# A change to a kernel

A Trainium2 kernel in Tile. Each change is traced through the code before it is run; then its result is given, and at the end why.

## The inputs

From the reference program:

~~~python
D_MODEL = 2048
BATCH = 1
SEQ = 256
DEPTH = 2
HEAD_DIM = 128
ROPE_THETA = 10000.0
NORM_EPS = 1e-6
Q_BLOCK = 128
GATHER_Q_BLOCK = 64
MLA_HEADS = 8
MLA_Q_RANK = 512
MLA_KV_RANK = 256
MLA_NOPE = 128
MLA_ROPE = 64
MLA_V = 128
DSA_HEADS = 8
IDX_HEADS = 16
IDX_DIM = 64
DSA_TOPK_MAX = 256
MOBA_HEADS = 8
MOBA_BLOCK = 256
MOBA_TOPK = 3
MOBA_Q_BLOCK = 32
DIL_HEADS = 8
DIL_PATTERNS = ((128, 1), (512, 4), (2048, 16))
D_FF = 4 * D_MODEL
EVEN_SPLITS = (MLA_Q_RANK, MLA_KV_RANK, MLA_ROPE, DSA_HEADS * HEAD_DIM, DSA_HEADS * HEAD_DIM, DSA_HEADS * HEAD_DIM, IDX_HEADS * IDX_DIM, IDX_DIM, IDX_HEADS)
EVEN_IN = sum(EVEN_SPLITS)
EVEN_OUT = MLA_HEADS * MLA_V + DSA_HEADS * HEAD_DIM
ODD_SPLITS = (MOBA_HEADS * HEAD_DIM,) * 3 + (DIL_HEADS * HEAD_DIM,) * 3
ODD_IN = sum(ODD_SPLITS)
ODD_OUT = (MOBA_HEADS + DIL_HEADS) * HEAD_DIM
N_EVEN = (DEPTH + 1) // 2
N_ODD = DEPTH // 2
kernel_name = 'hybrid_mla_dsa_moba_dilated'
_drawn_inputs = setup_inputs
def setup_inputs(seed: int = 0) -> dict:
    key = jax.random.key(seed)
    ks = jax.random.split(key, 14)
    def nrm(k, shape, fan_in):
        return jax.random.normal(k, shape, jnp.float32) * fan_in ** -0.5
    def gain(k, shape):
        return 1.0 + 0.02 * jax.random.normal(k, shape, jnp.float32)
    return {
        'x': jax.random.normal(ks[0], (BATCH, SEQ, D_MODEL), jnp.float32),
        'ln_mix': gain(ks[1], (DEPTH, D_MODEL)),
        'ln_mlp': gain(ks[2], (DEPTH, D_MODEL)),
        'ln_final': gain(ks[3], (D_MODEL,)),
        'e_w_in': nrm(ks[4], (N_EVEN, D_MODEL, EVEN_IN), D_MODEL),
        'e_g_q': gain(ks[5], (N_EVEN, MLA_Q_RANK)),
        'e_g_kv': gain(ks[6], (N_EVEN, MLA_KV_RANK)),
        'e_w_uq': nrm(ks[7], (N_EVEN, MLA_Q_RANK, MLA_HEADS * (MLA_NOPE + MLA_ROPE)), MLA_Q_RANK),
        'e_w_ukv': nrm(ks[8], (N_EVEN, MLA_KV_RANK, MLA_HEADS * (MLA_NOPE + MLA_V)), MLA_KV_RANK),
        'e_w_out': nrm(ks[9], (N_EVEN, EVEN_OUT, D_MODEL), EVEN_OUT),
        'o_w_in': nrm(ks[10], (N_ODD, D_MODEL, ODD_IN), D_MODEL),
        'o_w_out': nrm(ks[11], (N_ODD, ODD_OUT, D_MODEL), ODD_OUT),
        'mlp_w1': nrm(ks[12], (DEPTH, D_MODEL, D_FF), D_MODEL),
        'mlp_w2': nrm(ks[13], (DEPTH, D_FF, D_MODEL), D_FF),
    }
def setup_inputs(seed=0):
    import zlib
    import numpy as np
    out = dict(_drawn_inputs(seed))
    spreads = {}
    factors = {'ln_final': 25.655,
     'e_g_q': 8.0,
     'e_g_kv': 8.0,
     'ln_mlp': 8.0,
     'o_w_in': 8.0,
     'o_w_out': 8.0}
    for name, (base, spread) in spreads.items():
        noise = np.random.default_rng([zlib.crc32(name.encode()), seed]).standard_normal(out[name].shape)
        drawn = base * np.exp(spread * noise) if base else spread * noise
        out[name] = jnp.asarray(drawn.astype(out[name].dtype))
    for name, factor in factors.items():
        out[name] = (out[name] * factor).astype(out[name].dtype)
    return out
~~~

## The kernel

This version passes the check below. Parts that the changes do not touch are left out, as marked.

~~~python
# ... lines 1 to 7 stand in the diff
from concourse import mybir
from concourse._compat import with_exitstack
F32 = mybir.dt.float32
F32R = mybir.dt.float32r
I32 = mybir.dt.int32
AF = mybir.ActivationFunctionType
ALU = mybir.AluOpType
AX = mybir.AxisListType
PSUM = bass.MemoryType.PSUM
P = 128
S = 256
D = 2048
NT = S // P
KT = D // P
FF = 4 * D
HD = 128
NEG = -1.0e30
# ... lines 25 to 30 left out
KEYS = P + S
NG = 4 * KT + 6
CONSTS = (("ident", 128), ("cosT", S), ("sinT", S), ("cc64", 128), ("ss64", 128), ("causal", KEYS), ("dil", KEYS))
def shape_constants():
# ... lines 35 to 41 left out
    causal = np.where(k <= q, 0.0, NEG)
    n = np.zeros((S, S))
    for window, dil in ((128, 1), (512, 4), (2048, 16)):
        n += ((q - k) >= 0) & ((q - k) <= window) & ((q - k) % dil == 0)
    dilated = np.where(n > 0, np.log(np.maximum(n, 1.0)) / SC128, NEG)
    both = lambda a: np.concatenate([a[:P, :P], a[P:]], 1)
    c128, s128 = rope(128)
    c64, s64 = rope(64)
    rows = lambda a, b: np.concatenate([np.concatenate([a[:P], b[:P]], 1), np.concatenate([a[P:], b[P:]], 1)], 1)
    parts = [np.eye(P), np.concatenate([c128, c128], 1).T, np.concatenate([s128, -s128], 1).T, rows(c64, c64), rows(-s64, s64),
             both(causal), both(dilated)]
    return np.concatenate([a.astype(np.float32) for a in parts], 1)
@with_exitstack
def decoder_trunk(ctx, tc, const, x_in, ln_mix, ln_mlp, ln_final, e_w_in, e_g_q, e_g_kv, e_w_uq, e_w_ukv, e_w_out,
                  o_w_in, o_w_out, mlp_w1, mlp_w2, out):
    nc = tc.nc
    cpool = ctx.enter_context(tc.tile_pool(name="cpool", bufs=1))
    wpool = ctx.enter_context(tc.tile_pool(name="wpool", bufs=1))
    small = ctx.enter_context(tc.tile_pool(name="small", bufs=1))
    acc = ctx.enter_context(tc.tile_pool(name="acc", bufs=4, space=PSUM))
    ptr = ctx.enter_context(tc.tile_pool(name="ptr", bufs=2, space=PSUM))
    psc = ctx.enter_context(tc.tile_pool(name="psc", bufs=2, space=PSUM))
    uid = [0]
# ... lines 65 to 76 stand in the diff
    gains = cpool.tile([P, NG], F32, name="gains")
    xv = x_in[0].rearrange("(t p) d -> p t d", p=P)
    def load_x(a, b):
        nc.sync.dma_start(x[:, :, a:b], xv[:, :, a:b])
    load_x(0, 256)
    nc.sync.dma_start(ident, const[:, :P])
    warm = small.tile([P, 1], F32, name="warm")
    nc.vector.memset(warm, 0.0)
    nc.scalar.activation(warm, warm, AF.Exp)
    pend = deque()
    def tick(rate=1):
        for _ in range(min(rate, len(pend))):
            pend.popleft()()
    def idle(n):
        pend.extend([lambda: None] * n)
    def flush():
        tick(len(pend))
    slots = {"T4": 5, "v4": 2, "tk": 3}
    def take(pool, tag, shape, bufs, dt=F32):
        while slots[tag] == 0:
            pend.popleft()()
        slots[tag] -= 1
# ... lines 99 to 149 stand in the diff
        def rows(self, k0, n):
            ah, al = self.act
            wh, wl = self.w.get(k0, n)
            for kk in range(n):
                k = k0 + kk
# ... lines 155 to 184 stand in the diff
        v = small.tile([P, n], F32, name=nm("v"), tag="rs_v", bufs=2)
        nc.vector.tensor_scalar(v, ss, 1.0 / mean_over, EPS, op0=ALU.mult, op1=ALU.add)
        inverse_root(y, v, n)
    def inverse_root(y, v, n):
        b = small.tile([P, n], I32, name=nm("b"), tag="rs_b", bufs=2)
        t = small.tile([P, n], F32, name=nm("t"), tag="rs_t", bufs=2)
        nc.vector.tensor_scalar(b, v.bitcast(I32), 1, None, op0=ALU.logical_shift_right)
        nc.vector.tensor_scalar(y.bitcast(I32), b, -1.0, 1597463007.0, op0=ALU.mult, op1=ALU.add)
        for _ in range(3):
            nc.vector.scalar_tensor_tensor(t, y, -0.5, y, op0=ALU.mult, op1=ALU.mult)
            nc.vector.tensor_mul(t, t, v)
            nc.vector.scalar_tensor_tensor(y, t, 1.5, y, op0=ALU.add, op1=ALU.mult)
    def sumsq(dst, src):
        junk = wpool.tile([P, 512], F32, name=nm("junk"), tag="junk", bufs=1)
        nc.scalar.activation(junk[:, : src.shape[-1]], src, AF.Square, accum_out=dst)
    def scaled_transpose(src, gain, dst_h, dst_l):
        def part(k0):
            pt = ptr.tile([P, 2, S], F32, name=nm("pt"), tag="pt")
            for j in range(2):
                for t in range(NT):
                    transposed(pt[:, j, t * P : t * P + P], src(t, k0 + j))
            for j in range(2):
                k = k0 + j
                nc.scalar.activation(dst_h[:, k, :], pt[:, j, :], AF.Copy, scale=gain[:, k : k + 1])
                nc.vector.scalar_tensor_tensor(dst_l[:, k, :], pt[:, j, :], gain[:, k : k + 1], dst_h[:, k, :].bitcast(F32),
                                               op0=ALU.mult, op1=ALU.subtract)
        return [partial(part, k0) for k0 in range(0, dst_h.shape[1], 2)]
    def norm_block(i, n, ss, late=False):
# ... lines 213 to 217 left out
        parts = scaled_transpose(lambda t, k: x[:, t, n * 512 + k * P : n * 512 + (k + 1) * P],
                                gains[:, i * KT + 4 * n : i * KT + 4 * n + 4], xh[:, 4 * n : 4 * n + 4, :], xl[:, 4 * n : 4 * n + 4, :])
        return parts + [square] if late else parts
    def new_ss(n=4):
        return small.tile([P, NT, n], F32, name=nm("ss"))
    def finish_norm(ss):
        tot = small.tile([P, NT], F32, name=nm("tot"), tag="tot", bufs=2)
        r = small.tile([P, NT], F32, name=nm("r"))
        nc.vector.tensor_reduce(tot, ss, axis=AX.X, op=ALU.add)
        rsqrt(r, tot, NT, D)
        return r
    def rope(dst, src, nh, hd, t, r):
# ... lines 230 to 237 stand in the diff
        nc.vector.scalar_tensor_tensor(b[:, :, :h], v[:, :, h:], r, bc(ss[:, :h]), op0=ALU.mult, op1=ALU.mult)
        nc.vector.scalar_tensor_tensor(b[:, :, h:], v[:, :, :h], r, bc(ss[:, h:]), op0=ALU.mult, op1=ALU.mult)
        nc.vector.tensor_add(dst.rearrange("p (n d) -> p n d", d=hd), a, b)
    def rope_tables(pool, r):
        tab = pool.tile([P, 2, S], F32, name=nm("tab"))
        pend.append(partial(fill_tables, tab, r))
        return tab
    def fill_tables(tab, r):
        ones = wpool.tile([P, P], F32, name=nm("ones"), tag="junk", bufs=1)
# ... lines 247 to 253 stand in the diff
        nc.vector.tensor_mul(tab[:, 1, :], pd[:, :S], C["sinT"])
    def heads(pool, src, tab, rate=1):
        o = [bank((P, 2, S)) for _ in range(2)]
        w = Weights([src], KT)
        for i in range(KT // 2):
            wh, wl = w.get(2 * i, 2)
            for f in range(4):
                fs = slice(f * P, f * P + P)
                for kk in range(2):
                    k = 2 * i + kk
                    mm(o[f // 2][:, f % 2, :], (wh[:, kk, fs], wl[:, kk, fs]), (xh[:, k, :], xl[:, k, :]),
                       k == 0 and f % 2 == 0, k == KT - 1, skip_group_check=True)
            tick(rate)
# ... lines 267 to 274 stand in the diff
            nc.vector.tensor_mul(b[H:], o[j][:H], two(tab[:H, 1, :]))
            nc.vector.tensor_add(dst[:, 2 * j : 2 * j + 2, :], a, b)
        return dst
    def attend(pool, scores, bias, scale, values, oh, ol, o0, done):
        pr, po = {}, {}
        def weigh(h):
            ps = psc.tile([P, 512], F32, name=nm("ps"), tag="ps")
            mx = small.tile([P, 2], F32, name=nm("mx"), tag="mx", bufs=4)
            sm = pool.tile([P, KEYS], F32, name=nm("sm"), tag="sm", bufs=3)
            su = small.tile([P, 2], F32, name=nm("su"), tag="su", bufs=4)
            for t, (a, n) in enumerate(SPAN):
                scores(h, ps[:, a : a + n], t)
            for t, (a, n) in enumerate(SPAN):
# ... lines 288 to 304 left out
        def mix(h):
# ... lines 306 to 309 left out
            if h % 2:
                hi, lo = oh[:, o0 + h - 1 : o0 + h + 1, :], ol[:, o0 + h - 1 : o0 + h + 1, :]
# ... lines 312 to 315 left out
        def part(i):
            if 0 <= i - 3 < 4:
                mix(i - 3)
            if 0 <= i - 2 < 4:
                turn(i - 2)
            if i < 4:
                weigh(i)
        return [partial(part, i) for i in range(7)]
    def plain_transpose(tok, dst, done=None):
        def part(k0):
            n = min(2, nk - k0)
            pt = ptr.tile([P, 2, S], F32, name=nm("pt"), tag="pt")
            for j in range(n):
                for t in range(NT):
                    transposed(pt[:, j, t * P : t * P + P], tok[t][:, (k0 + j) * P : (k0 + j + 1) * P])
            dst(k0, n, pt[:, :n, :])
            if done and k0 + n == nk:
                done()
        nk = tok[0].shape[1] // P
# ... lines 335 to 337 left out
        nc.vector.tensor_tensor(lo, src, hi.bitcast(F32), op=ALU.subtract)
    def rotated(pool, o, hd, r, width=512):
# ... lines 340 to 345 left out
    def split_rows(pool, o, hd, r):
        tok = rotated(pool, o, hd, r)
        hi, lo = (take(pool, "T4", [P, 4, S], 5, F32R) for _ in range(2))
# ... lines 349 to 360 left out
        def f(h, o, t):
            nc.tensor.matmul(o, q[:, h, t * P : t * P + P], k[:, h, : SPAN[t][1]], start=True, stop=True)
# ... lines 363 to 366 left out
    def project_out(oT, w, ss, i):
        def finish(n, o):
# ... lines 369 to 371 left out
            pend.extend(norm_block(i, n, ss))
        cols = [w[:, n * 512 : n * 512 + 512] for n in range(4)]
        g = [TokenGemm(oT, KT, [cols[n]]) for n in range(2)]
        for n in range(2):
            for j in range(6):
                g[n].step(j)
                tick()
        flush()
        for n in range(2):
            for j in range(6, 8):
                g[n].step(j)
            finish(n, g[n].o)
# ... lines 384 to 390 stand in the diff
            nc.sync.dma_start(rows[n : n + g.shape[0], :], g)
            n += g.shape[0]
        pg = psc.tile([P, 512], F32, name=nm("pg"), tag="ps")
        transposed(pg[:, :n], rows[:n, :])
        nc.vector.tensor_copy(gains[:, at : at + n], pg[:, :n])
    def even_mixer(ss):
# ... lines 397 to 406 stand in the diff
            load_x(256, 512)
            parts[0][0]()
            g.rows(0, 1)
            g.w.load()
            parts[0][1]()
            g.rows(1, 1)
            load_x(512, 1024)
            g.w.load()
            parts[1][0]()
            g.step(1)
            parts[1][1]()
            load_x(1024, 1536)
            g.step(2)
            parts[0][2]()
            parts[2][0]()
            g.step(3)
            parts[2][1]()
            load_x(1536, 2048)
# ... lines 425 to 431 stand in the diff
                parts[n][2]()
            g.step(6)
            g.step(7)
            r = finish_norm(ss)
            tab = rope_tables(pool, r)
            cq = take(pool, "v4", [P, NT, 512], 2)
            s2 = small.tile([P, 2, NT], F32, name="s2")
            r2 = small.tile([P, 2, NT], F32, name="r2")
            for t in range(NT):
                nc.vector.tensor_scalar_mul(cq[:, t, :], g.o[t], r[:, t : t + 1])
                sumsq(s2[:, 0, t : t + 1], cq[:, t, :])
            rsqrt(r2[:, 0, :], s2[:, 0, :], NT, 512)
# ... lines 444 to 453 left out
            kk = [take(pool, "tk", [P, 2, 2, 128], 3) for _ in range(NT)]
# ... lines 455 to 476 left out
            def index_score(t, hp):
                n = SPAN[t][1]
                ps = psc.tile([P, 2, S], F32, name=nm("pi"), tag="ps")
# ... lines 480 to 489 left out
            def choose(t, i):
                a, n = SPAN[t]
                causal = C["causal"][:, a : a + n]
# ... lines 493 to 497 left out
                if i == TOPK // 8 - 1:
                    nc.vector.tensor_scalar(work[t], work[t], -2.0e38, NEG, op0=ALU.is_gt, op1=ALU.mult)
                    nc.vector.tensor_tensor(work[t], work[t], causal, op=ALU.min)
            for j in range(2):
                qi.append(split_rows(pool, gemm_tok(act, KT, [w[:, 3904 + j * 512 : 4416 + j * 512]]), 64, r))
            for hp in range(8):
                for t in range(NT):
                    pend.append(partial(index_score, t, hp))
            pend.append(lambda: give("T4", 4))
            for i in range(TOPK // 8):
                for t in range(NT):
                    pend.append(partial(choose, t, i))
            def latent_q(g):
# ... lines 511 to 517 stand in the diff
                    wl4 = wl[:, 0, :].rearrange("p (h c) -> p h c", c=192)
                    for h in range(4):
                        mm(pn[h // 2][:, h % 2, :], (wh4[:, h, :128], wl4[:, h, :128]), (cqh[:, k, :], cql[:, k, :]),
                           k == 0 and h % 2 == 0, k == 3, skip_group_check=True)
                    for t in range(NT):
                        c = slice(t * P, t * P + P)
                        mm(pe[:, t, :].rearrange("p (h c) -> p h c", c=64), (cqh[:, k, c], cql[:, k, c]),
                           (wh4[:, :, 128:], wl4[:, :, 128:]), k == 0 and t == 0, k == 3, skip_group_check=True)
                    tick()
                qn = take(pool, "T4", [P, 4, S], 5)
                for j in range(2):
                    nc.scalar.copy(qn[:, 2 * j : 2 * j + 2, :], pn[j])
                tok = rotated(pool, [pe[:, t, :] for t in range(NT)], 64, None, 256)
                qp = []
                def turn():
                    qp.append(pool.tile([P, 2, S], F32, name=nm("qp"), tag="qp", bufs=1))
                    for p in plain_transpose([tk[:, :256] for tk in tok], lambda k0, n, src: nc.scalar.copy(qp[0], src), lambda: give("tk", 2)):
                        p()
                pend.append(turn)
                return qn, qp
            def latent_kv(g):
# ... lines 539 to 545 stand in the diff
                        c = slice(t * P, t * P + P)
                        mm(pv[t].rearrange("p (h c) -> p h c", c=128), (ckh[:, k, c], ckl[:, k, c]),
                           [h[:, :, 128:] for h in wts[k]], k == 0, k == 1)
                tick()
                for k in range(2):
                    for h in range(4):
                        mm(pk[h // 2][:, h % 2, :], [a[:, h, :128] for a in wts[k]], (ckh[:, k, :], ckl[:, k, :]),
                           k == 0 and h % 2 == 0, k == 1, skip_group_check=True)
                tick()
                kn = take(pool, "T4", [P, 4, S], 5)
                for j in range(2):
                    nc.scalar.copy(kn[:, 2 * j : 2 * j + 2, :], pk[j])
# ... lines 558 to 560 left out
            for g in range(2):
# ... lines 562 to 569 left out
                pend.extend(attend(pool, scores, C["causal"], SCMLA, lambda h, t, v=vl: v[:, t, h * HD : (h + 1) * HD], oh, ol, 4 * g, heads_done))
                k = heads(pool, dsa_cols(1, g), tab, 2)
                pend.extend(attend(pool, dot128(q, k), dsa, SC128, lambda h, t, v=v: v[:, t, h * HD : (h + 1) * HD], oh, ol, 8 + 4 * g, heads_done))
            ss = new_ss()
            project_out((oh, ol), e_w_out[0], ss, 2)
        return ss
    def odd_mixer(ss):
# ... lines 577 to 586 stand in the diff
                    c0 = m * 3072 + g * 512
                    q = heads(pool, w[:, c0 : c0 + 512], tab)
                    k = heads(pool, w[:, c0 + 1024 : c0 + 1536], tab)
                    v = value_rows(pool, gemm_tok(act, KT, [w[:, c0 + 2048 : c0 + 2560]]), r)
                    pend.extend(attend(pool, dot128(q, k), C["dil"] if m else C["causal"], SC128,
                                       lambda h, t, v=v: v[:, t, h * HD : (h + 1) * HD], oh, ol, 8 * m + 4 * g, heads_done))
            ss = new_ss()
            project_out((oh, ol), o_w_out[0], ss, 3)
# ... lines 595 to 676 stand in the diff
        nc.vector.tensor_tensor_reduce(junk[:, : cs.stop - cs.start], x[:, t, cs], x[:, t, cs], 1.0 / D, pre[:, t : t + 1],
                                       op0=ALU.mult, op1=ALU.add, accum_out=v)
        inverse_root(r, v, 1)
        xt = x[:, t, :]
        nc.vector.tensor_scalar_mul(xt[:, :512], xt[:, :512], r)
# ... lines 682 to 688 stand in the diff
_INS = ["x", "ln_mix", "ln_mlp", "ln_final", "e_w_in", "e_g_q", "e_g_kv", "e_w_uq", "e_w_ukv", "e_w_out", "o_w_in",
        "o_w_out", "mlp_w1", "mlp_w2"]
def build(shapes):
    import concourse.bacc as _bacc
    nc = _bacc.Bacc("TRN2", target_bir_lowering=False, num_devices=1)
    args = [nc.dram_tensor(f"in_{n}_dram", list(s), F32, kind="ExternalInput").ap() for n, s in shapes.items()]
    args.append(nc.dram_tensor("out_0_dram", [1, S, D], F32, kind="ExternalOutput").ap())
    with tile.TileContext(nc, schedule_with_timeline_sim=True) as tc:
        decoder_trunk(tc, *args)
    return nc
def kernel(**inputs):
    from concourse.bass_utils import run_bass_kernel_spmd as _run
# ... lines 701 to 706 left out
~~~

## The check

Each version is built for the chip and then run in the instruction-level simulator with its race detector on. The run must end, and the outputs must be finite and agree with the reference within bounds. A version can fail by a data race, a semaphore race, a deadlock, NaN or inf, wrong values, a read of memory that it has not written, or a refusal by the build. The simulator fills memory that was never written with NaN and refuses most reads of bytes that still belong to an earlier tile. Tile gives a tile its slot at its first write; tiles of one tag take their slots in the order in which the code first writes them, while other ready work may be reordered; a deadlock over slots is found when the kernel is built.

## Change 1, to the kernel above

~~~diff
--- before.py
+++ after.py
@@ -1,7 +1,6 @@
 from collections import deque
 from contextlib import ExitStack
 from functools import partial
-from itertools import count
 import numpy as np
 import concourse.bass as bass
 import concourse.tile as tile
@@ -65,12 +64,22 @@
     def nm(s):
         uid[0] += 1
         return f"{s}_{uid[0]}"
-    cst = cpool.tile([P, sum(n for _, n in CONSTS)], F32, name="cst")
-    C, at = {}, 0
-    for name, n in CONSTS:
-        C[name] = cst[:, at : at + n]
-        at += n
-    ident = C["ident"]
+    ident = cpool.tile([P, P], F32, name="ident")
+    C, mix = {}, []
+    def load_constants(pool, names):
+        at, n = {}, 0
+        for name, w in CONSTS:
+            at[name] = n
+            n += w
+        t = pool.tile([P, sum(dict(CONSTS)[name] for name in names)], F32, name=nm("cst"))
+        n = begin = 0
+        for i, name in enumerate(names):
+            w = dict(CONSTS)[name]
+            C[name] = t[:, n : n + w]
+            n += w
+            if i + 1 == len(names) or at[names[i + 1]] != at[name] + w:
+                nc.sync.dma_start(t[:, begin:n], const[:, at[name] + w - (n - begin) : at[name] + w])
+                begin = n
     x = cpool.tile([P, NT, D], F32, name="x")
     xx = cpool.tile([P, KT, 2, S], F32R, name="xx")
     xh, xl = xx[:, :, 0, :], xx[:, :, 1, :]
@@ -99,51 +108,50 @@
         return pool.tile(shape, dt, name=nm(tag), tag=tag, bufs=bufs)
     def give(tag, n=1):
         slots[tag] += n
+    def raw_tile(n=1024):
+        return wpool.tile([P, 1024], F32, name=nm("raw"), tag="raw", bufs=6)[:, :n]
+    def half_tiles(n=1024):
+        return [wpool.tile([P, 1024], F32R, name=nm(h), tag=h, bufs=3)[:, :n] for h in ("wh", "wl")]
+    def split(hi, lo, raw, on=nc.vector):
+        nc.scalar.copy(hi, raw)
+        on.tensor_tensor(lo, raw, hi.bitcast(F32), op=ALU.subtract)
     class Weights:
         def __init__(self, srcs, nk, loads=None):
             self.srcs, self.width = srcs, sum(s.shape[-1] for s in srcs)
-            self.loads = deque(loads or [(k, min(4, nk - k)) for k in range(0, nk, 4)])
+            self.loads = deque(loads or [(k, 2) for k in range(0, nk, 2)])
             self.raw = deque()
-        def flat(self, tag, dt, n, bufs, size):
-            t = wpool.tile([P, size], dt, name=nm(tag), tag=tag, bufs=bufs)
-            return t[:, : n * self.width].rearrange("p (k n) -> p k n", n=self.width)
         def load(self):
             at, n = self.loads.popleft()
-            raw = self.flat("raw", F32, n, 3, 2048)
+            raw = raw_tile(n * self.width).rearrange("p (k n) -> p k n", n=self.width)
             c = 0
             for s in self.srcs:
                 w = s.shape[-1]
                 nc.sync.dma_start(raw[:, :, c : c + w], s[at * P : (at + n) * P, :].rearrange("(k p) n -> p k n", p=P))
                 c += w
             self.raw.append((at, n, raw))
-        def get(self, k, n, into=None):
+        def get(self, k, n):
             if not self.raw:
                 self.load()
-            at, m, raw = self.raw[0]
-            raw = raw[:, k - at : k - at + n, :]
-            if k + n == at + m:
-                self.raw.popleft()
-            hi, lo = into or (self.flat("wh", F32R, n, 3, 1024), self.flat("wl", F32R, n, 3, 1024))
-            nc.scalar.copy(hi, raw)
-            nc.vector.tensor_tensor(lo, raw, hi.bitcast(F32), op=ALU.subtract)
-            return hi, lo
+            assert self.raw[0][:2] == (k, n)
+            raw = self.raw.popleft()[2]
+            halves = [h.rearrange("p (k n) -> p k n", n=self.width) for h in half_tiles(n * self.width)]
+            split(*halves, raw)
+            return halves
     def mm(o, a, b, first, last, **kw):
         ah, al = a
         bh, bl = b
         nc.tensor.matmul(o, ah, bh, start=first, stop=False, **kw)
         nc.tensor.matmul(o, ah, bl, start=False, stop=False, **kw)
         nc.tensor.matmul(o, al, bh, start=False, stop=last, **kw)
-    turns = count()
-    def bank(shape=(P, 512), wide=False):
-        if wide and next(turns) % 6 >= 4:
-            return psc.tile(list(shape), F32, name=nm("acc"), tag="ps")
-        return acc.tile(list(shape), F32, name=nm("acc"), tag="acc")
+    def bank(shape=(P, 512), of=acc):
+        tag = {acc: "acc", ptr: "pt", psc: "ps"}[of]
+        return of.tile(list(shape), F32, name=nm("bank"), tag=tag)
     class TokenGemm:
-        def __init__(self, act, nk, srcs, wide=False, loads=None):
+        def __init__(self, act, nk, srcs, loads=None):
             self.act, self.nk = act, nk
             self.w = Weights(srcs, nk, loads)
             self.width = self.w.width
-            self.o = [bank(wide=wide) for _ in range(NT)]
+            self.o = [bank() for _ in range(NT)]
             self.steps = nk // 2
         def step(self, i):
             self.rows(2 * i, 2)
@@ -155,30 +163,12 @@
                 for t in range(NT):
                     c = slice(t * P, t * P + P)
                     mm(self.o[t][:, : self.width], (ah[:, k, c], al[:, k, c]), (wh[:, kk, :], wl[:, kk, :]), k == 0, k == self.nk - 1)
-    def gemm_tok(act, nk, srcs, rate=1, wide=False):
-        g = TokenGemm(act, nk, srcs, wide)
+    def gemm_tok(act, nk, srcs, rate=1):
+        g = TokenGemm(act, nk, srcs)
         for i in range(g.steps):
             g.step(i)
             tick(rate)
         return g.o
-    class FeatGemm:
-        def __init__(self, src, wide=False):
-            self.w = Weights([src], KT)
-            self.o = [bank((P, 2, S), wide) for _ in range(4)]
-            self.steps = KT // 2
-        def step(self, i):
-            wh, wl = self.w.get(2 * i, 2)
-            for f in range(4):
-                fs = slice(f * P, f * P + P)
-                for kk in range(2):
-                    k = 2 * i + kk
-                    nc.tensor.matmul(self.o[f], wh[:, kk, fs], xx[:, k], start=k == 0, stop=False, skip_group_check=True)
-                    nc.tensor.matmul(self.o[f][:, 0, :], wl[:, kk, fs], xx[:, k, 0], start=False, stop=k == KT - 1, skip_group_check=True)
-        def run(self):
-            for i in range(self.steps):
-                self.step(i)
-                tick()
-            return self.o
     def transposed(o, src):
         nc.tensor.transpose(o, src, ident[: src.shape[0], : src.shape[0]])
     def rsqrt(y, ss, n, mean_over):
@@ -230,8 +220,8 @@
         cc = C["cc64"][:, t * hd : t * hd + hd]
         ss = C["ss64"][:, t * hd : t * hd + hd]
         h = hd // 2
-        a = wpool.tile([P, 512], F32, name=nm("ra"), tag="ra", bufs=1)[:, : nh * hd].rearrange("p (n d) -> p n d", d=hd)
-        b = wpool.tile([P, 512], F32, name=nm("rb"), tag="rb", bufs=1)[:, : nh * hd].rearrange("p (n d) -> p n d", d=hd)
+        a = mix[-1].tile([P, 512], F32, name=nm("ra"), tag="ra", bufs=1)[:, : nh * hd].rearrange("p (n d) -> p n d", d=hd)
+        b = mix[-1].tile([P, 512], F32, name=nm("rb"), tag="rb", bufs=1)[:, : nh * hd].rearrange("p (n d) -> p n d", d=hd)
         v = src.rearrange("p (n d) -> p n d", d=hd)
         bc = lambda c: c.unsqueeze(1).to_broadcast([P, nh, c.shape[-1]])
         nc.vector.scalar_tensor_tensor(a, v, r, bc(cc), op0=ALU.mult, op1=ALU.mult)
@@ -247,7 +237,7 @@
         nc.vector.memset(ones, 1.0)
         pd = psc.tile([P, 512], F32, name=nm("pd"), tag="ps")
         for t in range(NT):
-            diag = wpool.tile([P, P], F32, name=nm("diag"), tag=("ra", "rb")[t], bufs=1)
+            diag = mix[-1].tile([P, P], F32, name=nm("diag"), tag=("ra", "rb")[t], bufs=1)
             nc.vector.tensor_scalar_mul(diag, ident, r[:, t : t + 1])
             nc.tensor.matmul(pd[:, t * P : t * P + P], ones, diag, start=True, stop=True)
         nc.vector.tensor_mul(tab[:, 0, :], pd[:, :S], C["cosT"])
@@ -267,8 +257,8 @@
         dst = take(pool, "T4", [P, 4, S], 5)
         H = HD // 2
         for j in range(2):
-            a = wpool.tile([P, 2, S], F32, name=nm("ra"), tag="ra", bufs=1)
-            b = wpool.tile([P, 2, S], F32, name=nm("rb"), tag="rb", bufs=1)
+            a = mix[-1].tile([P, 2, S], F32, name=nm("ra"), tag="ra", bufs=1)
+            b = mix[-1].tile([P, 2, S], F32, name=nm("rb"), tag="rb", bufs=1)
             two = lambda tb: tb.unsqueeze(1).to_broadcast([tb.shape[0], 2, S])
             nc.vector.tensor_mul(a, o[j], two(tab[:, 0, :]))
             nc.vector.tensor_mul(b[:H], o[j][H:], two(tab[H:, 1, :]))
@@ -384,7 +374,7 @@
         for n in range(2, 4):
             finish(n, gemm_tok(oT, KT, [cols[n]]))
     def load_gains(at, gs):
-        rows = wpool.tile([P, P], F32, name=nm("rows"), tag="ra", bufs=1)
+        rows = mix[-1].tile([P, P], F32, name=nm("rows"), tag="ra", bufs=1)
         n = 0
         for g in gs:
             g = g.rearrange("l (k p) -> (l k) p", p=P)
@@ -397,10 +387,11 @@
         w = e_w_in[0]
         with ExitStack() as st:
             pool = st.enter_context(tc.tile_pool(name="even", bufs=1))
+            mix.append(pool)
             oh = pool.tile([P, KT, S], F32R, name="oh")
             ol = pool.tile([P, KT, S], F32R, name="ol")
             act = (xh, xl)
-            g = TokenGemm(act, KT, [w[:, 0:512]], loads=[(0, 1), (1, 1), (2, 2)] + [(k, 4) for k in range(4, KT, 4)])
+            g = TokenGemm(act, KT, [w[:, 0:512]], loads=[(0, 1), (1, 1)] + [(k, 2) for k in range(2, KT, 2)])
             parts = [norm_block(0, n, ss, True) for n in range(4)]
             g.w.load()
             load_gains(0, [ln_mix])
@@ -425,7 +416,7 @@
             g.step(4)
             parts[3][0]()
             load_gains(2 * KT, [ln_mlp, e_g_q, e_g_kv])
-            nc.sync.dma_start(cst[:, P:], const[:, P:])
+            load_constants(pool, ("cosT", "sinT", "cc64", "ss64", "causal"))
             g.step(5)
             parts[3][1]()
             for n in range(1, 4):
@@ -511,7 +502,7 @@
                 wq = e_w_uq[0][:, g * 768 : (g + 1) * 768]
                 pn = [bank((P, 2, S)) for _ in range(2)]
                 pe = bank((P, NT, S))
-                wts = Weights([wq], 4, [(0, 2), (2, 2)])
+                wts = Weights([wq], 4, [(k, 1) for k in range(4)])
                 for k in range(4):
                     wh, wl = wts.get(k, 1)
                     wh4 = wh[:, 0, :].rearrange("p (h c) -> p h c", c=192)
@@ -539,7 +530,7 @@
                 wkv = e_w_ukv[0][:, g * 1024 : (g + 1) * 1024]
                 pv = [bank() for _ in range(2)]
                 pk = [bank((P, 2, S)) for _ in range(2)]
-                src, wts = Weights([wkv], 2), []
+                src, wts = Weights([wkv], 2, [(0, 1), (1, 1)]), []
                 for k in range(2):
                     wts.append([h[:, 0, :].rearrange("p (h c) -> p h c", c=256) for h in src.get(k, 1)])
                     for t in range(NT):
@@ -577,10 +568,12 @@
         w = o_w_in[0]
         with ExitStack() as st:
             pool = st.enter_context(tc.tile_pool(name="odd", bufs=1))
+            mix.append(pool)
             oh = pool.tile([P, KT, S], F32R, name="oh2")
             ol = pool.tile([P, KT, S], F32R, name="ol2")
             act = (xh, xl)
             r = finish_norm(ss)
+            load_constants(pool, ("cosT", "sinT", "causal", "dil"))
             tab = rope_tables(pool, r)
             for m in range(2):
                 for g in range(2):
@@ -595,82 +588,268 @@
         return ss
     def mlp(layer, ss, done, tail=None):
         w1, w2 = mlp_w1[layer], mlp_w2[layer]
-        NCH = 4
+        CHUNKS = (2, 3, 3, 3, 3, 2)
         with ExitStack() as st:
             pool = st.enter_context(tc.tile_pool(name=f"mlp{layer}", bufs=1))
-            def halves():
-                return (pool.tile([P, 16, S], F32R, name=nm("hh"), tag="hh", bufs=2),
-                        pool.tile([P, 16, S], F32R, name=nm("hl"), tag="hl", bufs=2))
-            def up(c):
-                hh, hl = halves()
-                for n in range(4):
-                    c0 = c * 2048 + n * 512
-                    o = FeatGemm(w1[:, c0 : c0 + 512], True).run()
-                    for j in range(0, 4, 2):
-                        f = slice(n * 4 + j, n * 4 + j + 2)
-                        both = pool.tile([P, 2, 2, S], F32, name=nm("both"), tag="both", bufs=2)
-                        a = pool.tile([P, 2, S], F32, name=nm("a"), tag="a", bufs=2)
-                        for i in range(2):
-                            nc.scalar.copy(both[:, i], o[j + i])
-                        nc.vector.tensor_add(a, both[:, :, 0, :], both[:, :, 1, :])
-                        nc.vector.scalar_tensor_tensor(a, a, 0.0, a, op0=ALU.max, op1=ALU.mult)
-                        nc.scalar.copy(hh[:, f, :], a)
-                        nc.vector.tensor_tensor(hl[:, f, :], a, hh[:, f, :].bitcast(F32), op=ALU.subtract)
-                return hh, hl
+            st.enter_context(tc.manual_schedule())
+            later = deque()
+            rr = small.tile([P, NT], F32, name=nm("rr"))
+            def rows(src, k):
+                return src[k * P : (k + 2) * P, :].rearrange("(k p) n -> p k n", p=P)
+            def wide_tiles(n):
+                return [pool.tile([P, 1792], F32R, name=nm(h), tag=h, bufs=2)[:, :n] for h in ("sh", "sl")]
+            class Step:
+                def load(self):
+                    self.raw = raw_tile()
+                    nc.sync.dma_start(self.raw.rearrange("p (k n) -> p k n", k=2), self.src)
+                def nothing(self):
+                    pass
+                sums = more_sums = split = product = end = nothing
+            def combine(t, a):
+                return [lambda: nc.vector.tensor_tensor(t[:, :, 0:2], a[:, :, 0:1].to_broadcast([P, 2, 2, 128]), a[:, :, 1:3], op=ALU.subtract),
+                        lambda: nc.vector.tensor_tensor(t[:, :, 2], a[:, :, 1], t[:, :, 1], op=ALU.subtract),
+                        lambda: nc.vector.tensor_tensor(t[:, :, 3], a[:, :, 3], t[:, :, 2], op=ALU.subtract)]
+            class Unit:
+                def __init__(self, c, n):
+                    self.c, self.n, self.src = c, n, w1[:, (sum(CHUNKS[:c]) + n) * 512 :][:, :512]
+                    self.ready = False
+                def leave(self, o):
+                    self.a = pool.tile([P, 2, 4, 128], F32, name=nm("a"), tag="a", bufs=3)
+                    av = self.a.rearrange("p j (k t) n -> p (j k) (t n)", t=NT)
+                    for f in range(4):
+                        half = pool.tile([P, S], F32, name=nm("half"), tag="half", bufs=2)
+                        nc.scalar.copy(half, o[f][:, 1, :])
+                        nc.vector.tensor_add(av[:, f], o[f][:, 0, :], half)
+                    nc.scalar.activation(self.a, self.a, AF.Relu)
+                    nc.scalar.activation(self.a, self.a, AF.Square)
+                    self.ready = True
+                def build(self):
+                    def first():
+                        self.halves = [pool.tile([P, 2, 8, 128], F32R, name=nm(h), tag=f"{h}{self.n}", bufs=1) for h in ("ah", "al")]
+                        split(*(h[:, :, :4] for h in self.halves), self.a)
+                    def last():
+                        split(*(h[:, :, 4:] for h in self.halves), t)
+                    if self.c == len(CHUNKS) - 1:
+                        return [first]
+                    t = pool.tile([P, 1024], F32, name=nm("T"), tag="T", bufs=2).rearrange("p (j s n) -> p j s n", s=4, n=128)
+                    return [first] + combine(t, self.a) + [last]
+                def slot(self, p, s):
+                    return [h[:, p, s, :] for h in self.halves]
+            class Up(Step):
+                def __init__(self, unit, i, on):
+                    self.unit, self.i, self.on = unit, i, on
+                    self.src = rows(unit.src, 2 * i)
+                def split(self):
+                    self.w = half_tiles()
+                    split(*self.w, self.raw, self.on)
+                def product(self):
+                    u, i = self.unit, self.i
+                    if i == 0:
+                        u.o = [bank((P, 2, S)) for _ in range(4)]
+                    if u.c + u.n == 0 and i == 5:
+                        flush()
+                    wh, wl = (w.rearrange("p (k n) -> p k n", k=2) for w in self.w)
+                    for f in range(4):
+                        fs = slice(f * P, f * P + P)
+                        for kk in range(2):
+                            k = 2 * i + kk
+                            nc.tensor.matmul(u.o[f], wh[:, kk, fs], xx[:, k], start=k == 0, stop=False, skip_group_check=True)
+                            nc.tensor.matmul(u.o[f][:, 0, :], wl[:, kk, fs], xx[:, k, 0], start=False, stop=k == KT - 1, skip_group_check=True)
+                def end(self):
+                    if self.i == KT // 2 - 1:
+                        self.unit.leave(self.unit.o)
+            class Plain(Step):
+                def __init__(self, block, i, units, cs, c, wide):
+                    self.block, self.i, self.units, self.cs, self.c, self.wide = block, i, units, cs, c, wide
+                    self.pairs = 2 * len(units)
+                    self.src = rows(w2[:, cs], 4 * sum(CHUNKS[:c]) + 2 * i)
+                    self.n = 2 * (cs.stop - cs.start)
+                def load(self):
+                    self.raw = raw_tile(self.n)
+                    nc.sync.dma_start(self.raw.rearrange("p (k n) -> p k n", k=2), self.src)
+                def split(self):
+                    self.w = wide_tiles(self.n) if self.wide else half_tiles(self.n)
+                    split(*self.w, self.raw)
+                def product(self):
+                    b, i, n = self.block, self.i, self.n // 2
+                    if i == 0:
+                        b["o"] = [bank(of=b["of"]) for _ in range(NT)]
+                    wh, wl = (w.rearrange("p (k n) -> p k n", k=2) for w in self.w)
+                    for kk in range(2):
+                        for t in range(NT):
+                            mm(b["o"][t][:, :n], self.units[i // 2].slot(i % 2, 2 * kk + t), (wh[:, kk], wl[:, kk]),
+                               i + kk == 0, i == self.pairs - 1 and kk == 1)
+                def end(self):
+                    if self.i == self.pairs - 1:
+                        for t in range(NT):
+                            add(t, self.cs, self.block["o"][t][:, : self.n // 2])
+            class Seven(Step):
+                PRODUCTS = ((0, 0, 1, 1), (0, 1, 6, 6), (1, 0, 4, 5), (1, 1, 5, 4), (2, 0, 2, 7), (2, 1, 7, 2), (3, 0, 3, 3))
+                def __init__(self, block, i, units, cs, c):
+                    self.block, self.i, self.units, self.cs = block, i, units, cs
+                    self.pairs = 2 * len(units)
+                    self.src = rows(w2[:, cs], 4 * sum(CHUNKS[:c]) + 2 * i)
+                def sums(self):
+                    self.t = pool.tile([P, 1024], F32, name=nm("T"), tag="T", bufs=2)
+                    b, t = (v.rearrange("p (s n) -> p s n", n=256) for v in (self.raw, self.t))
+                    nc.gpsimd.tensor_add(t[:, 0:2], b[:, 1:3], b[:, 0:1].to_broadcast([P, 2, 256]))
+                def more_sums(self):
+                    b, t = (v.rearrange("p (s n) -> p s n", n=256) for v in (self.raw, self.t))
+                    nc.vector.tensor_add(t[:, 2], t[:, 0], b[:, 2])
+                    nc.vector.tensor_add(t[:, 3], t[:, 2], b[:, 3])
+                def split(self):
+                    self.w = wide_tiles(1792)
+                    split(*(w[:, :768] for w in self.w), self.raw[:, 256:])
+                    split(*(w[:, 768:] for w in self.w), self.t)
+                def product(self):
+                    b, i = self.block, self.i
+                    if i == 0:
+                        b["o"] = [bank((P, 2, 256), of) for of in (psc, psc, ptr, ptr)]
+                    wh, wl = (w.rearrange("p (s n) -> p s n", n=256) for w in self.w)
+                    for q, j, sa, sb in self.PRODUCTS:
+                        mm(b["o"][q][:, j, :], self.units[i // 2].slot(i % 2, sa), (wh[:, sb - 1], wl[:, sb - 1]), i == 0 and j == 0,
+                           i == self.pairs - 1, skip_group_check=True)
+                def end(self):
+                    if self.i < self.pairs - 1:
+                        return
+                    o = self.block["o"]
+                    (p1, p6), (p7, p5), (p4, p3), (p2, _) = ((b[:, 0, :], b[:, 1, :]) for b in o)
+                    c1 = pool.tile([P, 256], F32, name=nm("c1"), tag="c1", bufs=1)
+                    v = pool.tile([P, 2, 512], F32, name=nm("v"), tag="v", bufs=1)
+                    u2, u3, u4 = v[:, 1, 256:], v[:, 0, :256], v[:, 1, :256]
+                    nc.scalar.copy(c1, p1)
+                    nc.vector.tensor_tensor(u2, p6, c1, op=ALU.subtract)
+                    nc.vector.tensor_add(v[:, :, :256], o[1], u2.unsqueeze(1).to_broadcast([P, 2, 256]))
+                    nc.vector.tensor_tensor(v[:, 0, 256:], p4, u3, op=ALU.subtract)
+                    nc.vector.tensor_add(u3, p5, u3)
+                    nc.vector.tensor_add(u4, p3, u4)
+                    nc.vector.tensor_add(u2, p2, c1)
+                    for t in range(NT):
+                        later.append((None, partial(add, t, self.cs, v[:, t, :])))
             def add(t, cs, o):
                 nc.vector.scalar_tensor_tensor(x[:, t, cs], o, rr[:, t : t + 1], x[:, t, cs], op0=ALU.mult, op1=ALU.add)
-            def down(c, h):
-                last = c == NCH - 1
-                blocks = [slice(n * 512, n * 512 + 512) for n in range(4)]
-                if last and tail:
-                    blocks[3:] = [slice(1536, 1792)]
-                for n, cs in enumerate(blocks):
-                    o = gemm_tok(h, 16, [w2[c * 2048 : (c + 1) * 2048, cs]], wide=True)
-                    for t in range(NT):
-                        add(t, cs, o[t][:, : cs.stop - cs.start])
-                    if last:
-                        done(n, cs)
-                if last and tail:
-                    cs = slice(1792, 2048)
-                    wh, wl = halves()
-                    wts = Weights([w2[c * 2048 : (c + 1) * 2048, cs]], 16)
-                    for k in range(0, 16, 2):
-                        wts.get(k, 2, (wh[:, k : k + 2, :], wl[:, k : k + 2, :]))
-                    hh, hl = h
-                    for t in range(NT):
-                        o = bank()
-                        for k in range(16):
-                            ts = slice(t * P, t * P + P)
-                            mm(o[:, :256], (hh[:, k, ts], hl[:, k, ts]), (wh[:, k, :], wl[:, k, :]), k == 0, k == 15)
-                        add(t, cs, o[:, :256])
-                        tail(t, cs)
-            prev = up(0)
-            r = finish_norm(ss)
-            rr = small.tile([P, NT], F32, name=nm("rr"))
-            nc.vector.tensor_mul(rr, r, r)
-            for c in range(1, NCH):
-                cur = up(c)
-                down(c - 1, prev)
-                prev = cur
-            down(NCH - 1, prev)
+            class Call(Step):
+                def __init__(self, f):
+                    self.f = f
+                def load(self):
+                    pass
+                def product(self):
+                    self.f()
+            class Last(Step):
+                def __init__(self, j, k, cs, wide):
+                    self.wide, self.src = wide, w2[k * P : (k + 4) * P, cs].rearrange("(k p) n -> p k n", p=P)
+                def load(self):
+                    self.raw = raw_tile()
+                    nc.sync.dma_start(self.raw.rearrange("p (k n) -> p k n", k=4), self.src)
+                def split(self):
+                    w = wide_tiles(1024) if self.wide else half_tiles()
+                    split(*w, self.raw)
+                    self.w = [h.rearrange("p (k n) -> p k n", k=4) for h in w]
+            units = [[Unit(c, n) for n in range(m)] for c, m in enumerate(CHUNKS)]
+            last = len(CHUNKS) - 1
+            def ups(c, on):
+                return [Up(u, i, on) for u in units[c] for i in range(KT // 2)]
+            def downs(c):
+                seq = []
+                for n in range(4):
+                    block = {"of": psc}
+                    cs = slice(n * 512, n * 512 + 512)
+                    for i in range(2 * CHUNKS[c]):
+                        seq.append(Seven(block, i, units[c], cs, c) if n < 3 else Plain(block, i, units[c], cs, c, True))
+                return seq
+            def woven(a, b):
+                out, i = [], 0
+                for j, s in enumerate(b):
+                    while i < len(a) and i * len(b) <= j * len(a):
+                        out.append(a[i])
+                        i += 1
+                    out.append(s)
+                return out + a[i:]
+            order = ups(0, nc.vector)
+            def begin():
+                flush()
+                r = finish_norm(ss)
+                nc.vector.tensor_mul(rr, r, r)
+                for u in units[0]:
+                    u.ready = False
+                    for part in u.build():
+                        part()
+            order.append(Call(begin))
+            for c in range(last):
+                order += woven(ups(c + 1, nc.gpsimd), downs(c))
+            blocks = [slice(n * 512, n * 512 + 512) for n in range(4)]
+            if tail:
+                blocks[3] = slice(1536, 1792)
+            for n, cs in enumerate(blocks):
+                block = {"of": acc}
+                for i in range(2 * CHUNKS[last]):
+                    order.append(Plain(block, i, units[last], cs, last, i % 2 == 0))
+                order.append(Call(partial(done, n, cs)))
+            def queue_units(p):
+                for c in range(1, last + 1):
+                    for u in units[c]:
+                        if u.ready and p >= free[c - 1].get(u.n, 0):
+                            u.ready = False
+                            later.extend((u, part) for part in u.build())
+            free, use = [{} for _ in CHUNKS], {}
+            for p, s in enumerate(order):
+                if isinstance(s, (Plain, Seven)):
+                    u = s.units[s.i // 2]
+                    free[u.c][u.n] = p + 1
+                    use.setdefault((u.c, u.n), p)
+            need = {p: units[c][n] for (c, n), p in use.items()}
+            if tail:
+                cs, k0 = slice(1792, 2048), 4 * sum(CHUNKS[:last])
+                ends = [Last(j, k0 + 4 * j, cs, j % 2 == 0) for j in range(CHUNKS[last])]
+                order += ends
+            for p in range(-7, len(order)):
+                at = lambda q: order[q] if 0 <= q < len(order) else Call(None)
+                at(p + 7).load()
+                at(p + 2).split()
+                at(p + 3).more_sums()
+                at(p + 5).sums()
+                if p < 0:
+                    continue
+                while p in need and any(u is need[p] for u, _ in later):
+                    later.popleft()[1]()
+                at(p).product()
+                at(p).end()
+                queue_units(p + 1)
+                if later:
+                    later.popleft()[1]()
+                tick()
+            if tail:
+                for t in range(NT):
+                    o = bank()
+                    for k in range(4 * CHUNKS[last]):
+                        wh, wl = (h[:, k % 4, :] for h in ends[k // 4].w)
+                        mm(o[:, :256], units[last][k // 4].slot(k // 2 % 2, 2 * (k % 2) + t), (wh, wl), k == 0, k == 4 * CHUNKS[last] - 1)
+                    add(t, cs, o[:, :256])
+                    tail(t, cs)
     ss = even_mixer(new_ss())
     ss2 = new_ss()
     mlp(0, ss, lambda n, cs: pend.extend(norm_block(1, n, ss2)))
     ss = odd_mixer(ss2)
     ss3 = new_ss()
     fpool = ctx.enter_context(tc.tile_pool(name="fpool", bufs=1))
-    gf = fpool.tile([P, D], F32, name="gf")
-    nc.sync.dma_start(gf, ln_final.unsqueeze(0).to_broadcast([P, D]))
+    gf = {}
     ov = out[0].rearrange("(t p) d -> t p d", p=P)
     pre = small.tile([P, NT], F32, name="pre")
+    def last_gains(cs):
+        g = fpool.tile([P, 512], F32, name=nm("gf"), tag="gf", bufs=2)[:, : cs.stop - cs.start]
+        nc.sync.dma_start(g, ln_final[cs].unsqueeze(0).to_broadcast([P, cs.stop - cs.start]))
+        return g
     def both(n, cs):
+        gf = last_gains(cs)
         for t in range(NT):
             sumsq(ss3[:, t, n : n + 1], x[:, t, cs])
-            nc.vector.tensor_mul(x[:, t, cs], x[:, t, cs], gf[:, cs])
+            nc.vector.tensor_mul(x[:, t, cs], x[:, t, cs], gf)
         if n == 3:
             nc.vector.tensor_reduce(pre, ss3, axis=AX.X, op=ALU.add)
             nc.vector.tensor_scalar(pre, pre, 1.0 / D, EPS, op0=ALU.mult, op1=ALU.add)
     def leave(t, cs):
+        if t == 0:
+            gf[0] = last_gains(cs)
         v = small.tile([P, 1], F32, name=nm("v"))
         r = small.tile([P, 1], F32, name=nm("r"))
         junk = wpool.tile([P, 512], F32, name=nm("junk"), tag="junk", bufs=1)
@@ -682,7 +861,7 @@
         nc.scalar.activation(xt[:, 512:1024], xt[:, 512:1024], AF.Copy, scale=r)
         nc.vector.tensor_scalar_mul(xt[:, 1024:1536], xt[:, 1024:1536], r)
         nc.scalar.activation(xt[:, 1536 : cs.start], xt[:, 1536 : cs.start], AF.Copy, scale=r)
-        nc.vector.scalar_tensor_tensor(xt[:, cs], xt[:, cs], r, gf[:, cs], op0=ALU.mult, op1=ALU.mult)
+        nc.vector.scalar_tensor_tensor(xt[:, cs], xt[:, cs], r, gf[0], op0=ALU.mult, op1=ALU.mult)
         for h in range(0, D, 512):
             nc.sync.dma_start(ov[t][:, h : h + 512], xt[:, h : h + 512])
     mlp(1, ss, both, leave)
~~~

### Trace

1. Hunks in order.
 - The import of `count` goes. `cst` becomes a resident `ident` plus `load_constants(pool, names)`.
 - `raw` becomes 6 x 4 KiB; `wh`/`wl` stay 3 x 4 KiB; `Weights` loads two k-rows at a time, and `get` asserts an exact match. `bank` can take `acc`, `ptr` or `psc`. `FeatGemm` goes.
 - Tags `ra`/`rb` move to `mix[-1]`.
 - Load lists change in `even_mixer`, `latent_q` and `latent_kv`; the odd mixer loads its own constants.
 - `mlp` is rewritten as a software pipeline under `tc.manual_schedule()`, with tags `sh`,`sl`,`ah*`,`al*`,`T`,`a`,`half`,`c1`,`v`, and seven products in place of eight.
 - `gf` becomes 512-wide pieces, two buffers.

2. Constants. Is each name written before its read? The even list `cosT..causal` is contiguous, so it is one DMA of 1152 columns. The odd list breaks after `sinT`, since `at["causal"]` is not its end; the first DMA covers 512 columns and the second takes `causal`,`dil`, 768 columns. The source slice `at[name] + w - (n - begin)` is right for both. `dil` is read only in the odd mixer. `ident` has its own DMA from `const[:, :P]`.

3. `mix[-1]`. Each mixer appends its pool before `load_gains` or `rope_tables`. `fill_tables` is drained inside the mixer: `project_out` calls `flush()`. What remains for `mlp` is `norm_block`, which uses `ptr` only.

4. `Weights`. `step(i)` asks `(2i,2)`; the default loads are `(k,2)`. The first gemm loads (0,1),(1,1),(2,2) and reads `rows(0,1)`, `rows(1,1)`, `step(1)`. `latent_q` asks `(k,1)` at width 768, `latent_kv` `(k,1)` at 1024; all fit a 1024-column tile. Callers in the left-out lines cannot be checked.

5. Pipeline buffers. At iteration p: load p+7, split p+2, more_sums p+3, sums p+5, product p.
 - `raw`: positions p+2..p+7 are live at the load, 6 of 6.
 - `wh`/`wl`: p..p+2, 3 of 3.
 - `sh`/`sl`, two slots: at most two wide steps may fall in three neighbouring positions. With 24/24 the weave alternates. With 16 ups and 24 downs it runs a b b a b, never b b b. At the end it is b23, P0 wide, P1 narrow, P2 wide. All fit.

6. Unit life. `ah{n}` has one slot, so unit (c+1,n) may be built only after the last use of (c,n). `queue_units` tests `p >= free[c-1].get(u.n, 0)`, and `need` drains the queue before the first use. First weave: base 17, b13 at 50, b15 at 55, a23 at 56. Unit (1,0) is queued at 50, (1,1) at 55, (1,2) at 56; first uses are 58, 62, 66. Every unit is queued before its use. Last weave: (5,0) is queued at b19, (5,1) at b21, before P0. `a` holds three units of one chunk, which three slots allow.

7. Tag `T`, two slots, shared by `Seven.sums` and `Unit.build`. At the end of iteration p the Sevens among p+3..p+5 hold it. Unit (1,1): first at 55, combine at 56..58, last at 59. Unit (1,2): first at 60, first combine at 61. At 61 the Sevens at 64 (summed at 59) and 66 (summed at 61) both hold T. So the first write of the unit's T on VectorE needs the release by `split` of 64, whose VectorE half is written at 62. Kept strictly in code order on VectorE, that would be a cycle. Is the order binding? T tiles must be first written in code order: 62, 64, 66, unit. The split of 64 is not a first write of T; its inputs are complete and it depends on nothing of that unit, so it may go ahead. If ready work may pass a blocked instruction, the unit's T follows 64's release and the cycle opens. What `manual_schedule` forbids is not printed. This stays the open risk.

8. PSUM. An Up unit takes the four `acc` banks; `leave` reads them before the next unit. A Seven takes two `psc` and two `ptr`; `end` reads them before the next block. Old `pend` work using `ptr` drains by `flush()` in the first unit and in `begin`. `start` is set only for i == 0 and j == 0. The second column half is then overwritten on clear bits, which is what the Trainium skill's PSUM page describes for disjoint columns under one `first_mm`.

9. Seven products. Slots: a0=A11, a1=A21, a2=A12, a3=A22; t = A11-A21, A11-A12, A21-A11+A12, A22-t2. Weight sums: b0+b1, b0+b2, b0+b1+b2, all four.
 - p1=A21B12, p2=A22B22, u2=p6-p1.
 - p5+p7+u2 has B11 coefficient A11, B12 zero, B21 A12: C11.
 - p4-(p7+u2) gives A11B12+A12B22.
 - p3+p5+u2 gives A21B11+A22B21.
 - p2+c1 is C22.
 The aliasing in `v` is safe: `u2` is overwritten last. Each VectorE add has at most one PSUM input. The GpSimd operands are all SBUF, as the skill's PSUM page demands.

10. `later` adds. A block end queues two; the next is at least eight positions later. All pop before `done(n, cs)` reads x, since chunk 4's block 2 ends well before the final blocks.

11. Norm and gains. `begin` makes `rr` before any add. The final chunk reads no `xx`, so `norm_block` may rewrite it. `leave` at t = 0 fills `gf[0]`, which t = 1 reuses; two slots hold it.

12. Space in the second mlp, bytes per partition. Pool: 28672+12288+2048+49152+8192+1024+4096 = 105472. `wpool`: 24576+24576+2048 = 51200. `xx` 32768, `x` 16384, ident 512, gains 288, `gf` 4096. Sum 210720 against about 212992. That leaves about 2270 for `small`, some 70 tiles of 32 bytes; the printed ones are fewer, the left-out ones uncounted. It is tight but appears to fit.

13. Weighing. Arithmetic, indices, banks and unit lifetimes close. The riskiest access is the unit's first write of `T` at position 61, which needs the split of 64 to pass it on VectorE. The rule that ready work other than first writes of a tag may be reordered closes it, unless manual scheduling pins VectorE; then the build would report a deadlock. The forecast leans to a pass, with deadlock as the main alternative and space next.

Verdict before the run: it passes the check (chance of passing: 60 in 100).

### Result

The version deadlocked.

~~~text
DeadlockException: Deadlock detected!
Tile T_1003_5564 (needed by I-5718, InstTensorTensor from kernel.py::609) is waiting for a slot of tag 'T' of pool 'mlp0' (bufs=2); all of that tag's slots are held by T_1022_5639, T_1031_5700.
Tile raw_1039_5776 (needed by I-5777, InstDMACopy from kernel.py::604) is waiting for a slot of tag 'raw' of pool 'wpool' (bufs=6); all of that tag's slots are held by raw_1004_5566, raw_1019_5631, raw_1023_5659, raw_1028_5692, raw_1032_5719, raw_1035_5749.
If the tiles on a line above must be live at the same time, raise bufs= for their tag or give some of them another tag.
  line 883, in kernel: nc = build({n: a.shape for n, a in arrays.items()})
  line 875, in build: with tile.TileContext(nc, schedule_with_timeline_sim=True) as tc:
~~~

## Trying a fix

Step 7 found it. T_1003, unit (1,2), is first written by I-5718, `combine` at 609, at position 61. T_1022 (64) and T_1031 (66) hold both slots. VectorE stays in code order, so 64's split waits behind; raw_1004, also 64's, therefore blocks raw_1039.

~~~diff
--- before.py
+++ after.py
@@ -606,8 +606,8 @@
                     pass
                 sums = more_sums = split = product = end = nothing
-            def combine(t, a):
-                return [lambda: nc.vector.tensor_tensor(t[:, :, 0:2], a[:, :, 0:1].to_broadcast([P, 2, 2, 128]), a[:, :, 1:3], op=ALU.subtract),
-                        lambda: nc.vector.tensor_tensor(t[:, :, 2], a[:, :, 1], t[:, :, 1], op=ALU.subtract),
-                        lambda: nc.vector.tensor_tensor(t[:, :, 3], a[:, :, 3], t[:, :, 2], op=ALU.subtract)]
+            def combine(a):
+                return [lambda: [nc.vector.tensor_tensor(a[:, :, d], a[:, :, 0], a[:, :, s], op=ALU.subtract) for d, s in ((2, 2), (0, 1))],
+                        lambda: nc.vector.tensor_tensor(a[:, :, 1], a[:, :, 1], a[:, :, 2], op=ALU.subtract),
+                        lambda: nc.vector.tensor_tensor(a[:, :, 3], a[:, :, 3], a[:, :, 1], op=ALU.subtract)]
             class Unit:
                 def __init__(self, c, n):
@@ -629,9 +629,8 @@
                         split(*(h[:, :, :4] for h in self.halves), self.a)
                     def last():
-                        split(*(h[:, :, 4:] for h in self.halves), t)
+                        split(*(h[:, :, 4:] for h in self.halves), self.a)
                     if self.c == len(CHUNKS) - 1:
                         return [first]
-                    t = pool.tile([P, 1024], F32, name=nm("T"), tag="T", bufs=2).rearrange("p (j s n) -> p j s n", s=4, n=128)
-                    return [first] + combine(t, self.a) + [last]
+                    return [first] + combine(self.a) + [last]
                 def slot(self, p, s):
                     return [h[:, p, s, :] for h in self.halves]
@@ -685,5 +684,5 @@
                             add(t, self.cs, self.block["o"][t][:, : self.n // 2])
             class Seven(Step):
-                PRODUCTS = ((0, 0, 1, 1), (0, 1, 6, 6), (1, 0, 4, 5), (1, 1, 5, 4), (2, 0, 2, 7), (2, 1, 7, 2), (3, 0, 3, 3))
+                PRODUCTS = ((0, 0, 1, 1), (0, 1, 5, 6), (1, 0, 4, 5), (1, 1, 6, 4), (2, 0, 2, 7), (2, 1, 7, 2), (3, 0, 3, 3))
                 def __init__(self, block, i, units, cs, c):
                     self.block, self.i, self.units, self.cs = block, i, units, cs
~~~

Units form their sums inside `a` once `first` has split it, so tag `T` serves only `Seven`, at most two in three neighbouring positions. The middle sums trade slots, which `PRODUCTS` follows with 5 and 6 exchanged. `a` lives until `last`: unit (1,2) ends at 64, while the leaves at 71, 87 and 103 reuse the three slots. No bytes are added. The tight space total and left-out callers remain risks; a pass is likelier. Chance of passing: 77 in 100.

The patched version passed the check.

The pass bears out the cause for the check: with the unit's differences formed inside `a`, tag `T` serves only `Seven`, and the exchanged 5 and 6 in `PRODUCTS` give right values. The space total fitted too. The patched version was not run on a chip. It cures the fault for the check, later units such as (4,2) included. `a` is now held until `last`, and the first difference must wait for both halves of `first` to read it.

## Why change 1 failed

The deciding rule has two parts. By the stated check, tiles of one tag are first written in code order. By the message, VectorE work keeps its written order inside `tc.manual_schedule()`, since the deadlock fits no passing of a blocked subtraction. Before the change no tag `T` and no `tc.manual_schedule()` existed, so the MLP had neither the shared slots nor the fixed order.

On a chip. The build stops while the instructions are being ordered, so no program exists and nothing reaches a chip.

The trace in hindsight. Step 7 had the mechanism exactly, and said that strict code order "would be a cycle". It then supposed that ready work "may go ahead", and step 13 leaned on that. The printed line `st.enter_context(tc.manual_schedule())` spoke against it: the pipeline places each `split`, `sums` and `later` part by hand, which suggests that the order written is the order kept. Step 7 itself called what it forbids unprinted, yet the forecast leaned on the permissive reading.

Step 6 was right that every unit is queued before its use, but that shows nothing about slots: `build` called `pool.tile` at queuing, while the slot was to be taken at the first part of `combine`, five iterations later for unit (1,2). Step 6 also misplaces one unit. With 16 ups and 24 downs the last up stands between b22 and b23, so (5,1) is ready and queued only there and not at b21; that is still before P0, so the conclusion holds.

The positions 50, 55 and 56 and the first uses 58, 62 and 66 hold on a recount. Space was not what the build reported, and the patched version, which adds no bytes, fitted.

To carry over. When a hand-ordered pipeline puts two kinds of work on one tag, list first writes and last reads in code order per engine, and check that no first write needs a slot whose last reader is written later on the same engine, or must wait, through other engines, for work written later on it.
